# A change to a kernel

A Trainium2 kernel in Tile. Each change is traced through the code before it is run; then its result is given, and at the end why.

## The inputs

From the reference program:

~~~python
D_MODEL = 1024
BATCH = 1
SEQ = 512
DEPTH = 2
N_EVEN = (DEPTH + 1) // 2
N_ODD = DEPTH // 2
D_FF = 2816
POOL_WINDOWS = (2, 4, 8, 16)
POOL_GROUPS = len(POOL_WINDOWS)
POOL_DIM = D_MODEL // 2
POOL_GROUP_DIM = POOL_DIM // POOL_GROUPS
MLA_HEADS = 8
QK_NOPE_DIM = D_MODEL // 16
QK_ROPE_DIM = D_MODEL // 32
QK_HEAD_DIM = QK_NOPE_DIM + QK_ROPE_DIM
V_HEAD_DIM = D_MODEL // 16
Q_LORA_RANK = 3 * D_MODEL // 8
KV_LORA_RANK = D_MODEL // 4
ROPE_THETA = 10000.0
Q_BLOCK = 128
MIX_IN_EVEN = POOL_DIM + Q_LORA_RANK + KV_LORA_RANK + QK_ROPE_DIM
MIX_OUT_EVEN = POOL_DIM + MLA_HEADS * V_HEAD_DIM
CONV_DIM = D_MODEL
CONV_WIDTH = 3
NORM_EPS = 1e-6
kernel_name = "hybrid_pool_mla_shortconv_macaron"
_drawn_inputs = setup_inputs
def setup_inputs(seed: int = 0) -> dict:
    key = jax.random.key(seed)
    ks = iter(jax.random.split(key, 32))
    def dense(shape, fan_in):
        return jax.random.normal(next(ks), shape, jnp.float32) * (fan_in ** -0.5)
    def gain(shape):
        return 1.0 + 0.05 * jax.random.normal(next(ks), shape, jnp.float32)
    return {
        "x": jax.random.normal(next(ks), (BATCH, SEQ, D_MODEL), jnp.float32),
        "ffn1_norm": gain((DEPTH, D_MODEL)),
        "ffn1_w_gate": dense((DEPTH, D_MODEL, D_FF), D_MODEL),
        "ffn1_w_up": dense((DEPTH, D_MODEL, D_FF), D_MODEL),
        "ffn1_w_down": dense((DEPTH, D_FF, D_MODEL), D_FF),
        "mix_norm": gain((DEPTH, D_MODEL)),
        "ffn2_norm": gain((DEPTH, D_MODEL)),
        "ffn2_w_gate": dense((DEPTH, D_MODEL, D_FF), D_MODEL),
        "ffn2_w_up": dense((DEPTH, D_MODEL, D_FF), D_MODEL),
        "ffn2_w_down": dense((DEPTH, D_FF, D_MODEL), D_FF),
        "a_w_in": dense((N_EVEN, D_MODEL, MIX_IN_EVEN), D_MODEL),
        "a_q_a_norm": gain((N_EVEN, Q_LORA_RANK)),
        "a_w_q_up": dense((N_EVEN, Q_LORA_RANK, MLA_HEADS * QK_HEAD_DIM), Q_LORA_RANK),
        "a_kv_a_norm": gain((N_EVEN, KV_LORA_RANK)),
        "a_w_kv_up": dense((N_EVEN, KV_LORA_RANK, MLA_HEADS * (QK_NOPE_DIM + V_HEAD_DIM)), KV_LORA_RANK),
        "a_q_head_norm": gain((N_EVEN, QK_HEAD_DIM)),
        "a_k_head_norm": gain((N_EVEN, QK_HEAD_DIM)),
        "a_w_pool": dense((N_EVEN, POOL_GROUPS, POOL_GROUP_DIM, POOL_GROUP_DIM), POOL_GROUP_DIM),
        "a_pool_scale": gain((N_EVEN, POOL_DIM)),
        "a_w_out": dense((N_EVEN, MIX_OUT_EVEN, D_MODEL), MIX_OUT_EVEN),
        "c_w_in": dense((N_ODD, D_MODEL, 3 * CONV_DIM), D_MODEL),
        "c_conv_w": dense((N_ODD, CONV_WIDTH, CONV_DIM), CONV_WIDTH),
        "c_w_out": dense((N_ODD, CONV_DIM, D_MODEL), CONV_DIM),
    }
def setup_inputs(seed=0):
    import zlib
    import numpy as np
    out = dict(_drawn_inputs(seed))
    spreads = {}
    factors = {'a_q_a_norm': 8.0,
     'a_kv_a_norm': 5.918,
     'a_q_head_norm': 8.0,
     'a_k_head_norm': 8.0,
     'ffn2_norm': 7.751,
     'a_pool_scale': 7.855}
    for name, (base, spread) in spreads.items():
        noise = np.random.default_rng([zlib.crc32(name.encode()), seed]).standard_normal(out[name].shape)
        drawn = base * np.exp(spread * noise) if base else spread * noise
        out[name] = __import__('jax').numpy.asarray(drawn.astype(out[name].dtype))
    for name, factor in factors.items():
        out[name] = (out[name] * factor).astype(out[name].dtype)
    return out
~~~

## The kernel

This version passes the check below.

~~~python
from contextlib import ExitStack
import numpy as np
import concourse.bass as bass
import concourse.tile as tile
from concourse import mybir
from concourse._compat import with_exitstack
from concourse.masks import make_identity
F32 = mybir.dt.float32
F32R = mybir.dt.float32r
AF = mybir.ActivationFunctionType
ALU = mybir.AluOpType
AX = mybir.AxisListType
P = 128
D = 1024
T = 512
FF = 2816
NK = D // P
NF = FF // P
NT = T // P
EPS = 1e-6
H = 8
DN = 64
DR = 32
DQK = DN + DR
DV = 64
QL = 384
KVL = 256
WINDOWS = (2, 4, 8, 16)
SCALE = DQK ** -0.5
CH = 1024
NP = NF // 2
HT = T // 2
GROUPS = ((0, 4), (4, 8), (8, 11))
MASKED = -3.0e38
@with_exitstack
def trunk(ctx: ExitStack, tc: tile.TileContext, a, out):
    nc = tc.nc
    const = ctx.enter_context(tc.tile_pool(name="const", bufs=1))
    xp = ctx.enter_context(tc.tile_pool(name="xp", bufs=1))
    wp = ctx.enter_context(tc.tile_pool(name="wp", bufs=3))
    hx = ctx.enter_context(tc.tile_pool(name="hx", bufs=4))
    tp = ctx.enter_context(tc.tile_pool(name="tp", bufs=2))
    sp = ctx.enter_context(tc.tile_pool(name="sp", bufs=2))
    pp = ctx.enter_context(tc.tile_pool(name="pp", bufs=6, space=bass.MemoryType.PSUM))
    def bank(tag="bank", bufs=None):
        return pp.tile([P, 512], F32, tag=tag, name=tag, bufs=bufs)
    def held():
        return bank("held", 2)
    xt = xp.tile([P, NK, T], F32, tag="x", name="x")
    x = [xt[:, k] for k in range(NK)]
    gains = const.tile([P, 6, NK], F32, name="gains")
    nc.scalar.dma_start(out=gains, in_=a["gains"])
    ones = const.tile([P, 2], F32, name="ones")
    nc.vector.memset(ones, 1.0)
    eps = const.tile([P, 1], F32, name="eps")
    nc.vector.memset(eps, EPS)
    ident = const.tile([P, P], F32, name="ident")
    make_identity(nc, ident)
    RAW = 3
    now = [0, None]
    def split(raw, hi, lo):
        nc.scalar.copy(hi, raw)
        nc.vector.tensor_sub(lo, raw, hi.bitcast(F32))
    def raw_tile(name="raw"):
        return wp.tile([P, CH], F32, tag="raw", name=name, bufs=RAW)
    class Chunk:
        turn = 0
        def __init__(self, src, n):
            self.src, self.n = src, n
        def load(self):
            self.raw = raw_tile()
            nc.sync.dma_start(out=self.raw[:, :self.n], in_=self.src)
        def halves(self):
            hi = wp.tile([P, CH], F32R, tag="whi", name="whi")
            lo = wp.tile([P, CH], F32R, tag="wlo", name="wlo")
            split(self.raw[:, :self.n], hi[:, :self.n], lo[:, :self.n])
            return hi, lo
    class Seven(Chunk):
        def __init__(self, unit, step, srcs, n, turn):
            self.unit, self.step, self.srcs, self.n, self.turn = unit, step, srcs, n, turn
        def get(self, q, tag=None):
            t = now[1].tile([P, CH], F32, tag=tag, name=tag, bufs=2) if tag else raw_tile(f"a{q}")
            nc.sync.dma_start(out=t[:, :self.n], in_=self.srcs[q])
            return t[:, :self.n]
        def add(self, tag, q):
            nc.gpsimd.dma_start(out=self.unit[tag], in_=self.srcs[q], accum_op=ALU.add)
        def load(self):
            u, step = self.unit, self.step
            if step == "P5":
                u["sto"] = self.get(2, "sto")
                self.add("sto", 3)
            elif step == "P1":
                u["ar"] = self.get(0, "ar")
            elif step in ("P2", "P4"):
                u[step] = self.get({"P2": 1, "P4": 3}[step])
        def halves(self):
            tag = {"P1": "ar", "P7": "ar", "P2": "P2", "P4": "P4"}.get(self.step, "sto")
            self.raw = self.unit[tag]
            res = super().halves()
            if self.step in ("P1", "P5", "P6"):
                self.add(tag, {"P1": 2, "P5": 0, "P6": 1}[self.step])
            return res
    def seven(srcs, n, turn):
        unit = {}
        return {s: Seven(unit, s, srcs, n, turn) for s in ("P1", "P6", "P5", "P7", "P2", "P3", "P4")}
    def staggered(kinds, full):
        order = [(0, "P5"), (0, "P1")]
        for i, kind in enumerate(kinds):
            if i == full + 1:
                order += [(i, s) for s in ("P1", "P5", "P2", "P6")]
                order += [(i + 1, "P5"), (i, "P7"), (i + 1, "P1"), (i, "P3"), (i, "P4")]
            else:
                order += [(i, s) for s in ("P6", "P2", "P7")]
                if i + 1 == len(kinds) or i == full:
                    order += [(i, "P3"), (i, "P4")]
                else:
                    order += [(i + 1, "P5"), (i, "P3"), (i + 1, "P1"), (i, "P4")]
        return order
    chunks = []
    plans = {}
    for l in range(2):
        for f in ("ffn1", "ffn2"):
            if f == "ffn2":
                if l == 0:
                    chunks += [Chunk(a["a_lat"][j], CH) for j in range(5)]
                    chunks += [Chunk(a["a_kr"], NK * DR)]
                    chunks += [Chunk(a["a_u"][j], CH) for j in reversed(range(4))]
                    chunks += [Chunk(a["a_w_out"][j, :, :CH // 2], CH // 2) for j in range(NK)]
                    chunks += [Chunk(a["a_w_out"][j, :, CH // 2:], CH // 2) for j in range(NK)]
                else:
                    for j in range(NK):
                        chunks += [Chunk(a["c_w_in"][s * NK + j], CH) for s in (1, 2, 0)]
                    chunks += [Chunk(a["c_w_out"][j], CH) for j in range(NK)]
            gu = a[f + "_w_gu"][l]
            turn = len(plans) + 1
            chunks += [Chunk(gu[0, q], CH) for q in (0, 2, 1, 3)]
            what = []
            for gi, (p0, p1) in enumerate(GROUPS):
                last = gi + 1 == len(GROUPS)
                what += [("gu", p) for p in range(max(p0, 1), p1 + 1 - last) if ("gu", p) not in what]
                what += [("down", (gi, e)) for e in range(2)]
            units = []
            for kind, p in what:
                if kind == "gu":
                    units.append(seven([gu[p, q] for q in range(4)], CH, turn))
                else:
                    gi, e = p
                    p0, p1 = GROUPS[gi]
                    n = 2 * (p1 - p0) * P
                    w = a[f"{f}_w_down{gi}"][l]
                    units.append(seven([w[e, q] for q in range(4)], n, turn))
            order = staggered([k for k, _ in what], max(j for j, (k, _) in enumerate(what) if k == "gu"))
            plans[l, f] = what, order
            chunks += [units[i][s] for i, s in order]
    ready = []
    loaded = [0]
    used = [0]
    def weights(ahead=3, fetched=6):
        i = used[0]
        used[0] += 1
        while len(ready) < min(i + ahead, len(chunks)):
            while (loaded[0] < min(max(len(ready) + 1, i + fetched), len(chunks))
                   and chunks[loaded[0]].turn <= now[0]):
                chunks[loaded[0]].load()
                loaded[0] += 1
            ready.append(chunks[len(ready)].halves())
        return ready[i]
    def mm3(ps, wh, wl, ah, al, start, stop):
        nc.tensor.matmul(ps, wh, ah, start=start, stop=False)
        nc.tensor.matmul(ps, wh, al, start=False, stop=False)
        nc.tensor.matmul(ps, wl, ah, start=False, stop=stop)
    def column(ps, w, act, first=True, last=True):
        wh, wl = w
        for k, (ah, al) in enumerate(act):
            s = slice(k * P, (k + 1) * P)
            mm3(ps, wh[:, s], wl[:, s], ah, al, first and k == 0, last and k == len(act) - 1)
    xs = [None] * NK
    class Norm:
        acc = None
        late = []
    def scaled(k, which):
        g = gains[:, which, k:k + 1]
        if k % 2 == 0:
            Norm.tile = hx.tile([P, 4 * T + 64], F32R, tag="hx", name=f"xs{k}")
        xh, xl = (Norm.tile[:, c * T:(c + 1) * T] for c in (k % 2, 2 + k % 2))
        nc.scalar.activation(xh, x[k], AF.Copy, scale=g)
        nc.vector.scalar_tensor_tensor(xl, x[k], g, xh.bitcast(F32), ALU.mult, ALU.subtract)
        xs[k] = (xh, xl)
    def squares(k):
        sq = tp.tile([P, T], F32, tag="sq", name="sq")
        nc.scalar.activation(sq, x[k], AF.Square)
        if k >= NK - 2:
            Norm.late.append(sq)
        elif k == 0:
            Norm.acc = tp.tile([P, T], F32, tag="acc", name="acc", bufs=1)
            nc.gpsimd.tensor_copy(Norm.acc, sq)
        else:
            nc.gpsimd.tensor_add(Norm.acc, Norm.acc, sq)
    def norm_in(k, which):
        if k == 4:
            d = sp.tile([P, 1], F32, tag="nvs", name="d")
            nc.scalar.activation(d, eps, AF.Sqrt)
        squares(k)
        scaled(k, which)
    def begin():
        half = CH // 2
        c = chunks[0]
        raw = raw_tile()
        hi = wp.tile([P, CH], F32R, tag="whi", name="whi")
        lo = wp.tile([P, CH], F32R, tag="wlo", name="wlo")
        ready.append((hi, lo))
        loaded[0] = 1
        def w(e):
            src, r, h, o = (t.rearrange("p (s c) -> p s c", s=2)[:, :, e * half // 2:(e + 1) * half // 2]
                            for t in (c.src, raw, hi, lo))
            nc.sync.dma_start(out=r, in_=src)
            return lambda: split(r, h, o)
        def load(k):
            nc.sync.dma_start(out=x[k], in_=a["x"][k])
            return lambda: scaled(k, 0)
        idle = tp.tile([P, T], mybir.dt.bfloat16, tag="sq", name="idle")
        nc.vector.memset(idle, 0.0)
        warm = held()
        for _ in range(10):
            nc.tensor.matmul(warm, idle[:, :P], idle, start=True, stop=True)
        for f in [w(0), load(0), load(1), w(1), load(2), load(3)]:
            f()
        later = [load(k) for k in range(4, NK)]
        for k in range(4):
            squares(k)
        for k, f in enumerate(later):
            f()
            squares(4 + k)
    def rsqrt(v, n, tag):
        s = sp.tile([P, n], F32, tag=tag + "s", name="s")
        nc.scalar.activation(s, v, AF.Sqrt)
        r0 = sp.tile([P, n], F32, tag=tag + "r", name="r0")
        nc.vector.reciprocal(r0, s)
        c = sp.tile([P, n], F32, tag=tag + "c", name="c")
        nc.vector.tensor_mul(c, r0, r0)
        nc.vector.tensor_mul(c, c, v)
        nc.vector.tensor_scalar(c, c, -0.5, 1.5, ALU.mult, ALU.add)
        r = sp.tile([P, n], F32, tag=tag, name="r")
        nc.vector.tensor_mul(r, r0, c)
        return r
    def token_sums(ps, acc):
        for i in range(NT):
            nc.tensor.matmul(ps[:, 2 * i:2 * i + 2], acc[:, i * P:(i + 1) * P], ones,
                             start=True, stop=True)
    def norm_columns():
        ps = held()
        for sq in Norm.late:
            nc.vector.tensor_add(Norm.acc, Norm.acc, sq)
        Norm.late.clear()
        token_sums(ps, Norm.acc)
        v = sp.tile([P, NT], F32, tag="nv", name="nv")
        nc.vector.tensor_scalar(v, ps[:, 0:2 * NT:2], 1.0 / D, EPS, ALU.mult, ALU.add)
        return rsqrt(v, NT, "n")
    def norm_rows(r):
        rb = tp.tile([P, NT, P], F32, tag="sq", name="rb")
        nc.vector.tensor_copy(rb, r.unsqueeze(2).broadcast_to([P, NT, P]))
        ps = held()
        for i in range(NT):
            nc.tensor.matmul(ps[:, i * P:(i + 1) * P], rb[:, i, :], ident, start=True, stop=True)
        R = tp.tile([P, T], F32, tag="R", name="R", bufs=1)
        nc.scalar.copy(R, ps)
        return R, ps
    def ffn(l, f, which, after, first=False):
        what, order = plans[l, f]
        with ExitStack() as es:
            fp = es.enter_context(tc.tile_pool(name="fp", bufs=1))
            now[:] = now[0] + 1, fp
            fac = {b: fp.tile([P, 2, 4, HT], F32R, tag=f"f{b}", name=f"f{b}")
                   for b in ("B11", "T1", "N2", "B21", "T3", "N22", "T4")}
            right = {"P1": "B11", "P5": "T1", "P6": "N2", "P2": "B21", "P7": "T3", "P3": "N22", "P4": "T4"}
            def eight():
                return fp.tile([P, 8, HT], F32, tag="hz", name="hz")
            if first:
                begin()
            banks = [bank() for _ in range(4)]
            def quarter(outs, k0, start, stop, between=None):
                hi, lo = weights()
                for e, ps in enumerate(outs):
                    if e and between:
                        between()
                    for i in range(4):
                        s = slice((4 * e + i) * P, (4 * e + i + 1) * P)
                        mm3(ps, hi[:, s], lo[:, s], *xs[k0 + i], start and i == 0, stop and i == 3)
            quarter(banks[0:2], 0, True, False)
            rows = []
            norm = lambda: rows.extend(norm_rows(norm_columns()))
            quarter(banks[2:4], 0, True, False, None if first else norm)
            if first:
                norm()
            R, Rp = rows
            with tc.tile_pool(name="np", bufs=1) as np_:
                xn = [np_.tile([P, 4, T], F32, tag=f"xn{e}", name=f"xn{e}") for e in range(2)]
                def normal(e):
                    for i in range(4):
                        k = 4 * e + i
                        nc.vector.scalar_tensor_tensor(xn[e][:, i], x[k], gains[:, which, k:k + 1], R if e else Rp,
                                                       ALU.mult, ALU.mult)
                def factor(b, v, sign=1.0):
                    hi, lo = fac[b][:, 0], fac[b][:, 1]
                    if sign > 0:
                        split(v, hi, lo)
                    else:
                        nc.scalar.mul(hi, v, -1.0)
                        nc.vector.scalar_tensor_tensor(lo, v, -1.0, hi.bitcast(F32), ALU.mult, ALU.subtract)
                normal(0)
                b11, b12 = xn[0][:, :, :HT], xn[0][:, :, HT:]
                b21, b22 = xn[1][:, :, :HT], xn[1][:, :, HT:]
                factor("B11", b11)
                hz = eight()
                t1, t3 = hz[:, :4], hz[:, 4:]
                nc.vector.tensor_sub(t1, b12, b11)
                factor("T1", t1)
                normal(1)
                nc.vector.tensor_sub(t1, t1, b22)
                factor("N2", t1)
                factor("B21", b21)
                nc.vector.tensor_sub(t3, b22, b12)
                factor("T3", t3)
                factor("N22", b22, -1.0)
                nc.vector.scalar_tensor_tensor(t1, t1, -1.0, b21, ALU.mult, ALU.subtract)
                factor("T4", t1)
            quarter(banks[0:2], 4, False, True)
            quarter(banks[2:4], 4, False, True)
            hy = es.enter_context(tc.tile_pool(name="hy", bufs=5))
            hfac, four = {}, {}
            home = ({"B11": (0, 0), "N2": (0, 2), "N22": (1, 0), "B21": (1, 2)},
                    {"N22": (1, 1), "B11": (2, 0), "N2": (2, 2), "B21": (3, 0)},
                    {"B11": (3, 2), "N2": (4, 0), "B21": (4, 2), "N22": (5, 0)},
                    {"N22": (5, 1), "B11": (5, 2), "N2": (6, 0), "B21": (6, 2)})
            def put(p, names, src):
                j, c = home[p % 4][names[0]]
                j += 7 * (p // 4)
                if j not in four:
                    if j in (0, 1, 2, 7, 9, 10, 14):
                        t = hx.tile([P, 4 * T + 64], F32R, tag="hx", name="hh")[:, 48:48 + 4 * T]
                    else:
                        t = hy.tile([P, 4 * T], F32R, tag="hy", name="hh")
                    four[j] = t.rearrange("p (c f t) -> p c f t", c=2, f=4)
                v = four[j][:, :, c:c + len(names)]
                split(src, v[:, 0], v[:, 1])
                hfac.setdefault(p, {}).update({b: (v[:, 0, i], v[:, 1, i]) for i, b in enumerate(names)})
            B12, N22, B11, T1, N2, T3, B21, T4 = range(8)
            def blocks(p, hz, rest):
                if not rest:
                    nc.vector.tensor_sub(hz[:, T1], hz[:, B12], hz[:, B11])
                    nc.vector.tensor_add(hz[:, N2], hz[:, T1], hz[:, N22])
                    nc.vector.scalar_tensor_tensor(hz[:, T3], hz[:, N22], -1.0, hz[:, B12], ALU.mult, ALU.subtract)
                    if p % 4 < 2:
                        put(p, ("B11", "T1", "N2", "T3"), hz[:, B11:T3 + 1])
                    else:
                        put(p, ("B11", "T1"), hz[:, B11:T1 + 1])
                        put(p, ("N2", "T3"), hz[:, N2:T3 + 1])
                    put(p, ("N22",), hz[:, N22:N22 + 1])
                else:
                    nc.vector.scalar_tensor_tensor(hz[:, T4], hz[:, N2], -1.0, hz[:, B21], ALU.mult, ALU.subtract)
                    put(p, ("B21", "T4"), hz[:, B21:T4 + 1])
            hz = eight()
            for e in range(2):
                g, u = banks[2 * e:2 * e + 2]
                t = tp.tile([P, T], F32, tag="t", name="t")
                nc.vector.tensor_mul(t, g, R)
                nc.scalar.activation(t, t, AF.Silu)
                v = tp.tile([P, T], F32, tag="t", name="v")
                nc.vector.tensor_mul(v, u, R)
                if e == 0:
                    nc.vector.tensor_mul(hz[:, B11], v[:, :HT], t[:, :HT])
                    nc.vector.tensor_mul(hz[:, B12], v[:, HT:], t[:, HT:])
                else:
                    nc.vector.tensor_mul(hz[:, B21], v[:, :HT], t[:, :HT])
                    nc.vector.scalar_tensor_tensor(hz[:, N22], v[:, HT:], -1.0, t[:, HT:], ALU.mult, ALU.mult)
            live = {}
            def product(ps, e, w, acts, fresh):
                hi, lo = w
                for k, (ah, al) in enumerate(acts):
                    s = slice((e * len(acts) + k) * P, (e * len(acts) + k + 1) * P)
                    o = ps[:, e * HT:(e + 1) * HT]
                    last = e == 1 and k == len(acts) - 1
                    for i, (w_, a_) in enumerate(((hi, ah), (hi, al), (lo, ah))):
                        nc.tensor.matmul(o, w_[:, s], a_, start=fresh and e == 0 and k == 0 and i == 0,
                                         stop=last and i == 2, skip_group_check=True)
            def copied(ps, name):
                c = tp.tile([P, T], F32, tag="acc", name=name, bufs=1) if name == "x1" else \
                    fp.tile([P, T], F32, tag=name, name=name)
                nc.scalar.copy(c, ps)
                return c
            def gated(c, h, sign=1.0):
                nc.scalar.activation(c[:, :HT], c[:, :HT], AF.Silu)
                if sign > 0:
                    nc.vector.tensor_mul(h, c[:, HT:], c[:, :HT])
                else:
                    nc.vector.scalar_tensor_tensor(h, c[:, HT:], -1.0, c[:, :HT], ALU.mult, ALU.mult)
            def summed(name="c"):
                return tp.tile([P, T], F32, tag="t", name=name)
            def gate_up(i, p, s):
                u = live.setdefault(i, {})
                if s == "P2":
                    u["hz"] = eight()
                if s in ("P1", "P5", "P2"):
                    u[{"P1": "X", "P5": "Y", "P2": "Z"}[s]] = bank()
                ps = u["Z" if s == "P2" else "Y" if s in ("P5", "P3") else "X"]
                w = weights()
                b = fac[right[s]]
                for e in range(2):
                    product(ps, e, w, [(b[:, 0, k], b[:, 1, k]) for k in range(4)], s in ("P1", "P5", "P2"))
                hz = u.get("hz")
                if s == "P1":
                    u["x1"] = copied(ps, "x1")
                elif s == "P6":
                    u["x2"] = copied(ps, "x2")
                elif s == "P2":
                    c = summed()
                    nc.vector.tensor_add(c, u["Z"], u["x1"])
                    gated(c, hz[:, B11])
                elif s == "P7":
                    x3 = copied(ps, "x1")
                    c = summed()
                    nc.vector.tensor_sub(c, u["Y"], x3)
                    gated(c, hz[:, N22], -1.0)
                elif s == "P3":
                    c = summed()
                    nc.vector.scalar_tensor_tensor(c, u["Y"], -1.0, u["x2"], ALU.mult, ALU.add)
                    gated(c, hz[:, B12])
                    blocks(p, hz, False)
                elif s == "P4":
                    c = summed()
                    nc.scalar.activation(c[:, :HT], u["X"][:, :HT], AF.Silu, scale=-1.0)
                    nc.vector.scalar_tensor_tensor(hz[:, B21], u["X"][:, HT:], -1.0, c[:, :HT], ALU.mult, ALU.mult)
                    blocks(p, hz, True)
            def down(i, p, s):
                gi, e0 = p
                p0, p1 = GROUPS[gi]
                u = live.setdefault(i, {})
                if s in ("P1", "P5", "P2"):
                    u[{"P1": "X", "P5": "Y", "P2": "Z"}[s]] = bank()
                ps = u["Z" if s == "P2" else "Y" if s in ("P5", "P3") else "X"]
                w = weights()
                for e in range(2):
                    product(ps, e, w, [hfac[q][right[s]] for q in range(p0, p1)], s in ("P1", "P5", "P2"))
                o11, o12, o21, o22 = (xt[:, 4 * e0 + 2 * i2:4 * e0 + 2 * i2 + 2, j * HT:(j + 1) * HT]
                                      for i2 in range(2) for j in range(2))
                v = ps.rearrange("p (e t) -> p e t", t=HT)
                def add(o, sign):
                    nc.vector.scalar_tensor_tensor(o, v, 0.5 * sign, o, ALU.mult, ALU.add)
                add({"P1": o11, "P2": o11, "P6": o12, "P3": o12, "P7": o22, "P5": o22, "P4": o21}[s],
                    -1.0 if s in ("P7", "P3", "P4") else 1.0)
                if gi == len(GROUPS) - 1 and s == "P4":
                    for k in range(4 * e0, 4 * e0 + 4):
                        after(k)
            for n, (i, s) in enumerate(order):
                if n == 3:
                    blocks(0, hz, False)
                    blocks(0, hz, True)
                kind, p = what[i]
                (gate_up if kind == "gu" else down)(i, p, s)
    def store(m):
        (nc.sync if m % 2 else nc.scalar).dma_start(out=out[m], in_=x[m])
    def even_mixer(after):
        with ExitStack() as es:
            mp = es.enter_context(tc.tile_pool(name="mp", bufs=1))
            def one(shape, name, dt=F32):
                return mp.tile(shape, dt, tag=name, name=name)
            pcol = one([P, 4], "pcol")
            lcol = one([P, 5], "lcol")
            qcol = one([DQK, 2], "qcol")
            rcnt = one([P, 56], "rcnt")[:, :16]
            mask = one([P, P], "mask")
            nc.scalar.dma_start(out=pcol, in_=a["a_pool_scale"])
            nc.scalar.dma_start(out=lcol, in_=a["a_lat_gain"])
            nc.vector.memset(qcol, 1.0)
            nc.scalar.dma_start(out=qcol[0:DN, :], in_=a["a_head_gain_nope"])
            nc.scalar.dma_start(out=rcnt, in_=a["rcnt"].partition_broadcast(P))
            nc.gpsimd.memset(mask, 0.0)
            nc.gpsimd.affine_select(out=mask, in_=mask, compare_op=ALU.is_ge, fill=MASKED,
                                    base=0, pattern=[[-1, P]], channel_multiplier=1)
            qn = one([P, NT, H, DQK], "qn")
            kn = one([P, NT, H, DQK], "kn")
            vh = one([P, NT, H * DV], "vh", F32R)
            vl = one([P, NT, H * DV], "vl", F32R)
            with tc.tile_pool(name="ap", bufs=1) as ap:
                def apt(shape, name, dt=F32):
                    return ap.tile(shape, dt, tag=name, name=name)
                rope = apt([P, 2, NT, DR], "rope")
                rgain = apt([P, 2, DR], "rgain")
                nc.scalar.dma_start(out=rope, in_=a["rope"])
                nc.scalar.dma_start(out=rgain, in_=a["a_head_gain_rope"].partition_broadcast(P))
                CS = apt([P, 2, 2, NT, DR], "CS")
                for w in range(2):
                    for c in range(2):
                        nc.gpsimd.tensor_mul(CS[:, w, c], rope[:, c],
                                             rgain[:, w].unsqueeze(1).broadcast_to([P, NT, DR]))
                wq = []
                lat, accs = [], []
                for j in range(5):
                    n = H * DQK if j < 3 else H * (DN + DV)
                    raw = raw_tile()
                    nc.sync.dma_start(out=raw[:, :n], in_=a["a_w_q_up"][j] if j < 3 else a["a_w_kv_up"][j - 3])
                    z = bank()
                    column(z, weights(), xs)
                    hi = ap.tile([P, n], F32R, tag=f"uph{j}", name=f"uph{j}")
                    lo = ap.tile([P, n], F32R, tag=f"upl{j}", name=f"upl{j}")
                    split(raw[:, :n], hi, lo)
                    wq.append((hi, lo))
                    if j == 0:
                        r = norm_columns()
                    if j == 1:
                        R, _ = norm_rows(r)
                    zh = ap.tile([P, T], F32R, tag=f"zh{j}", name=f"zh{j}")
                    zl = ap.tile([P, T], F32R, tag=f"zl{j}", name=f"zl{j}")
                    g = lcol[:, j:j + 1]
                    nc.scalar.activation(zh, z, AF.Copy, scale=g)
                    nc.vector.scalar_tensor_tensor(zl, z, g, zh.bitcast(F32), ALU.mult, ALU.subtract)
                    lat.append((zh, zl))
                    if j in (0, 3):
                        acc = (tp if j == 0 else ap).tile([P, T], F32, tag="acc", name="lacc", bufs=1)
                        nc.scalar.activation(acc, z, AF.Square)
                        accs.append(acc)
                    else:
                        sq = tp.tile([P, T], F32, tag="sq", name="sq")
                        nc.scalar.activation(sq, z, AF.Square)
                        nc.gpsimd.tensor_add(accs[-1], accs[-1], sq)
                wh, wl = weights()
                zk = held()
                for k in range(NK):
                    w = slice(k * DR, (k + 1) * DR)
                    mm3(zk[:DR], wh[:, w], wl[:, w], *xs[k], k == 0, k == NK - 1)
                krT = apt([DR, T], "krT")
                nc.scalar.copy(krT, zk[:DR])
                zr = held()
                for i in range(NT):
                    nc.tensor.transpose(zr[:, i * DR:(i + 1) * DR], krT[:, i * P:(i + 1) * P], ident[:DR, :DR])
                kr = apt([P, NT, DR], "kr")
                ksum = apt([P, NT], "ksum")
                for i in range(NT):
                    sq = tp.tile([P, T], F32, tag="sq", name="sq")
                    o = zr[:, i * DR:(i + 1) * DR]
                    nc.scalar.activation(kr[:, i], o, AF.Copy, scale=r[:, i:i + 1])
                    nc.scalar.activation(sq[:, :DR], o, AF.Square, scale=r[:, i:i + 1],
                                         accum_out=ksum[:, i:i + 1])
                def rotate(eng, dst, src, w, shape, cs):
                    ta = ap.tile([P, H * DR], F32, tag="ra", name="ra", bufs=2)[:, :shape[1] * DR]
                    tb = ap.tile([P, H * DR], F32, tag="rbt", name="rbt", bufs=2)[:, :shape[1] * DR]
                    ta = ta.rearrange("p (h d) -> p h d", d=DR)
                    tb = tb.rearrange("p (h d) -> p h d", d=DR)
                    c, s = cs
                    eng.tensor_mul(ta, src, c)
                    eng.tensor_mul(tb, src, s)
                    hd = DR // 2
                    eng.tensor_sub(dst[:, :, 0:hd], ta[:, :, 0:hd], tb[:, :, hd:DR])
                    eng.tensor_add(dst[:, :, hd:DR], ta[:, :, hd:DR], tb[:, :, 0:hd])
                krot = apt([P, NT, DR], "krot")
                rotate(nc.gpsimd, krot, kr, 1, [P, NT, DR], (CS[:, 1, 0], CS[:, 1, 1]))
                ps = bank()
                token_sums(ps[:, 0:8], accs[0])
                token_sums(ps[:, 8:16], accs[1])
                r2 = sp.tile([P, NT], F32, tag="r2", name="r2")
                nc.vector.tensor_mul(r2, r, r)
                v = sp.tile([P, 2, NT], F32, tag="lv", name="lv")
                for w, n in ((0, QL), (1, KVL)):
                    nc.vector.scalar_tensor_tensor(v[:, w], ps[:, 8 * w:8 * w + 8:2], 1.0 / n, r2,
                                                   ALU.mult, ALU.mult)
                v = v.rearrange("p a b -> p (a b)")
                nc.vector.tensor_scalar(v, v, EPS, None, ALU.add)
                rl = rsqrt(v, 2 * NT, "l")
                sc = apt([P, 2, NT], "sc")
                nc.vector.tensor_mul(sc, rl.rearrange("p (a b) -> p a b", b=NT),
                                     r.unsqueeze(1).broadcast_to([P, 2, NT]))
                for i in range(NT):
                    s = slice(i * P, (i + 1) * P)
                    sq_i, skv_i = sc[:, 0, i:i + 1], sc[:, 1, i:i + 1]
                    qps = [bank(), bank()]
                    kps = [held(), bank()]
                    for hf in range(2):
                        o = qps[hf][:, :384]
                        c = slice(hf * 384, (hf + 1) * 384)
                        for k in range(3):
                            hi, lo = wq[k]
                            zh, zl = lat[k]
                            nc.tensor.matmul(o, zh[:, s], hi[:, c], start=k == 0, stop=False)
                            nc.tensor.matmul(o, zl[:, s], hi[:, c], start=False, stop=False)
                            nc.tensor.matmul(o, zh[:, s], lo[:, c], start=False, stop=k == 2)
                    for hf in range(2):
                        o = kps[hf]
                        c = slice(hf * 512, (hf + 1) * 512)
                        for k in range(2):
                            hi, lo = wq[3 + k]
                            zh, zl = lat[3 + k]
                            nc.tensor.matmul(o, zh[:, s], hi[:, c], start=k == 0, stop=False)
                            nc.tensor.matmul(o, zl[:, s], hi[:, c], start=False, stop=False)
                            nc.tensor.matmul(o, zh[:, s], lo[:, c], start=False, stop=k == 1)
                    m = sp.tile([P, 2, H], F32, tag="hm", name="hm")
                    for hf in range(2):
                        sq = tp.tile([P, T], F32, tag="sq", name="sq")
                        nc.scalar.activation(sq[:, :384], qps[hf][:, :384], AF.Square, scale=sq_i)
                        nc.vector.reduce_sum(m[:, 0, hf * 4:hf * 4 + 4],
                                             sq[:, :384].rearrange("p (h d) -> p h d", d=DQK), axis=AX.X)
                    sq = tp.tile([P, T], F32, tag="sq", name="sq")
                    nc.scalar.activation(sq, kps[0], AF.Square, scale=skv_i)
                    nc.vector.reduce_sum(m[:, 1], sq.rearrange("p (h d) -> p h d", d=DN), axis=AX.X)
                    nc.vector.tensor_scalar(m[:, 1], m[:, 1], ksum[:, i:i + 1], None, ALU.add)
                    m2 = m.rearrange("p a b -> p (a b)")
                    nc.vector.tensor_scalar(m2, m2, 1.0 / DQK, EPS, ALU.mult, ALU.add)
                    f = rsqrt(m2, 2 * H, "h")
                    F = sp.tile([P, 2, H], F32, tag="hF", name="hF")
                    nc.vector.tensor_scalar(F[:, 0], f[:, 0:H], sq_i, SCALE, ALU.mult, ALU.mult)
                    nc.vector.tensor_scalar(F[:, 1], f[:, H:2 * H], skv_i, None, ALU.mult)
                    for hf in range(2):
                        hs4 = slice(hf * 4, hf * 4 + 4)
                        nc.vector.tensor_mul(qn[:, i, hs4], qps[hf][:, :384].rearrange("p (h d) -> p h d", d=DQK),
                                             F[:, 0, hs4].unsqueeze(2).broadcast_to([P, 4, DQK]))
                    nc.vector.tensor_mul(kn[:, i, :, 0:DN], kps[0].rearrange("p (h d) -> p h d", d=DN),
                                         F[:, 1].unsqueeze(2).broadcast_to([P, H, DN]))
                    nc.gpsimd.tensor_mul(kn[:, i, :, DN:DQK],
                                         krot[:, i].unsqueeze(1).broadcast_to([P, H, DR]),
                                         f[:, H:2 * H].unsqueeze(2).broadcast_to([P, H, DR]))
                    rotate(nc.gpsimd, qn[:, i, :, DN:DQK], qn[:, i, :, DN:DQK], 0, [P, H, DR],
                           tuple(CS[:, 0, c, i].unsqueeze(1).broadcast_to([P, H, DR]) for c in range(2)))
                    nc.scalar.activation(vh[:, i], kps[1], AF.Copy, scale=skv_i)
                    nc.vector.scalar_tensor_tensor(vl[:, i], kps[1], skv_i, vh[:, i].bitcast(F32),
                                                   ALU.mult, ALU.subtract)
            cp = es.enter_context(tc.tile_pool(name="cp", bufs=1))
            mix = []
            for j in range(8):
                mix.append((cp.tile([P, T], F32R, tag=f"mh{j}", name=f"mh{j}"),
                            cp.tile([P, T], F32R, tag=f"ml{j}", name=f"ml{j}")))
            probs = [[cp.tile([P, 2 * (b + 1), 256], F32R, tag=f"p{b}{e}", name=f"p{b}{e}") for e in "hl"]
                     for b in range(2)]
            for b in range(2):
                for t in probs[b]:
                    nc.vector.memset(t[:, 2 * b + 1, 0:P].bitcast(F32), 0.0)
            raw = raw_tile()
            nc.sync.dma_start(out=raw[:, :4 * P], in_=a["a_w_pool"])
            wph, wpl = (cp.tile([P, 4 * P], F32R, tag=f"wp{e}", name=f"wp{e}") for e in range(2))
            split(raw[:, :4 * P], wph, wpl)
            def pooling():
                pooled = {}
                later = []
                def mapped(gi):
                    z = bank()
                    s = slice(gi * P, (gi + 1) * P)
                    mm3(z, wph[:, s], wpl[:, s], *pooled.pop(gi), True, True)
                    g = pcol[:, gi:gi + 1]
                    nc.scalar.activation(mix[gi][0], z, AF.Copy, scale=g)
                    nc.vector.scalar_tensor_tensor(mix[gi][1], z, g, mix[gi][0].bitcast(F32),
                                                   ALU.mult, ALU.subtract)
                def window(z, win):
                    u = tp.tile([P, T], F32, tag="t", name="u")
                    nc.vector.tensor_mul(u, z, R)
                    cur = u
                    step = 1
                    while step < win:
                        nxt = tp.tile([P, T], F32, tag="sq", name="pw")
                        nc.gpsimd.tensor_copy(nxt[:, :step], cur[:, :step])
                        nc.gpsimd.tensor_add(nxt[:, step:], cur[:, step:], cur[:, :T - step])
                        cur = nxt
                        step *= 2
                    e = win - 1
                    po = cp.tile([P, T], F32, tag="hf", name="po", bufs=2)
                    nc.gpsimd.tensor_mul(po[:, :e], cur[:, :e], rcnt[:, :e])
                    nc.gpsimd.tensor_sub(po[:, :e], po[:, :e], u[:, :e])
                    return u, cur, po, e
                def means(gi, u, cur, po, e):
                    nc.vector.scalar_tensor_tensor(po[:, e:], cur[:, e:], 1.0 / (e + 1), u[:, e:],
                                                   ALU.mult, ALU.subtract)
                    pooled[gi] = mix[6 + gi % 2]
                    split(po, *pooled[gi])
                for gi in reversed(range(len(WINDOWS))):
                    z = bank()
                    wh, wl = weights()
                    for k0 in range(0, NK, 2):
                        for k in (k0, k0 + 1):
                            s = slice(k * P, (k + 1) * P)
                            mm3(z, wh[:, s], wl[:, s], *xs[k], k == 0, k == NK - 1)
                        if k0 == 2 and gi < 2:
                            means(*later.pop(0))
                        if k0 == 6:
                            if gi < 2:
                                mapped(gi + 2)
                            later.append((gi, *window(z, WINDOWS[gi])))
                        yield
                open_y = {}
                def part(m, k0):
                    if k0:
                        open_y[m] = bank(), weights()
                    y, w = open_y[m]
                    column(y, [v[:, k0 * P:(k0 + 2) * P] for v in w], mix[k0:k0 + 2], k0 == 2, k0 == 0)
                    if not k0:
                        nc.vector.tensor_add(x[m], x[m], y)
                order = [(0, 2), (1, 2), (2, 2), (0, 0), (1, 0), (2, 0)]
                order += [(m, k0) for m in range(3, NK) for k0 in (2, 0)]
                means(*later.pop(0))
                yield
                mapped(1)
                for m, k0 in order:
                    if (m, k0) == (1, 2):
                        means(*later.pop())
                    if (m, k0) == (2, 2):
                        mapped(0)
                    part(m, k0)
                    yield
            qk = {}
            def heads_in(h):
                res = []
                for w, src in ((0, qn), (1, kn)):
                    ps = bank()
                    for i in range(NT):
                        nc.tensor.transpose(ps[:DQK, i * P:(i + 1) * P], src[:, i, h, :], ident)
                    hi = cp.tile([DQK, T], F32R, tag=f"qh{w}", name=f"qh{w}", bufs=2)
                    lo = cp.tile([DQK, T], F32R, tag=f"ql{w}", name=f"ql{w}", bufs=2)
                    g = qcol[:, w:w + 1]
                    nc.scalar.activation(hi, ps[:DQK], AF.Copy, scale=g)
                    nc.vector.scalar_tensor_tensor(lo, ps[:DQK], g, hi.bitcast(F32), ALU.mult, ALU.subtract)
                    res.append((hi, lo))
                qk[h] = res
            def scores(n):
                h, i = divmod(n, NT)
                if n == 0:
                    heads_in(0)
                if i == 1 and h + 1 < H:
                    heads_in(h + 1)
                (qh, ql), (kh, kl) = qk[h]
                s = slice(i * P, (i + 1) * P)
                w = (i + 1) * P
                c = slice(0, max(w, 256))
                ps = bank()
                nc.tensor.matmul(ps[:, c], qh[:, s], kh[:, c], start=True, stop=False)
                nc.tensor.matmul(ps[:, c], qh[:, s], kl[:, c], start=False, stop=False)
                nc.tensor.matmul(ps[:, c], ql[:, s], kh[:, c], start=False, stop=True)
                nc.vector.tensor_add(ps[:, s], ps[:, s], mask)
                nm = sp.tile([P, 1], F32, tag="nm", name="nm")
                nc.vector.reduce_max(nm, ps[:, :w], axis=AX.X, negate=True)
                p = cp.tile([P, T], F32, tag="p", name="p", bufs=3)
                sm = sp.tile([P, 1], F32, tag="sm", name="sm")
                nc.scalar.activation(p[:, :w], ps[:, :w], AF.Exp, bias=nm, accum_out=sm)
                return p, sm, w
            def normalise(p, sm, w):
                rs = sp.tile([P, 1], F32, tag="rs", name="rs")
                nc.vector.reciprocal(rs, sm)
                nc.vector.tensor_scalar(p[:, :w], p[:, :w], rs, None, ALU.mult)
            def turned(n, p, w):
                h, i = divmod(n, NT)
                nb = i + 1
                ps = bank()
                for kt in range(nb):
                    nc.tensor.transpose(ps[:, kt * P:(kt + 1) * P], p[:, kt * P:(kt + 1) * P], ident)
                hi, lo = probs[i // 2]
                c = slice((i % 2) * P, (i % 2 + 1) * P)
                src = ps[:, :w].rearrange("p (k q) -> p k q", q=P)
                nc.scalar.copy(hi[:, :nb, c], src)
                nc.vector.tensor_sub(lo[:, :nb, c], src, hi[:, :nb, c].bitcast(F32))
            def values(n):
                h, i = divmod(n, NT)
                if i % 2 == 0:
                    return
                nb = i + 1
                hi, lo = probs[i // 2]
                pair = h // 2
                d = slice(pair * P, (pair + 1) * P)
                if i == 1:
                    out_ps[h] = held()
                o = out_ps[h][:, (i // 2) * 256:(i // 2 + 1) * 256]
                for kt in range(nb):
                    mm3(o, vh[:, kt, d], vl[:, kt, d], hi[:, kt], lo[:, kt], kt == 0, kt == nb - 1)
                if i == 3:
                    rows = slice((h % 2) * DV, (h % 2 + 1) * DV)
                    mh, ml = mix[4 + pair]
                    nc.scalar.copy(mh[rows], out_ps[h][rows])
                    nc.vector.tensor_sub(ml[rows], out_ps[h][rows], mh[rows].bitcast(F32))
            out_ps = {}
            fill = pooling()
            live = {}
            N = H * NT
            for _ in range(6):
                next(fill)
            for n in range(N + 3):
                with tc.high_priority(200):
                    if n < N:
                        live[n] = scores(n)
                    if 0 <= n - 1 < N:
                        normalise(*live[n - 1])
                    if 0 <= n - 2 < N:
                        p, _, w = live.pop(n - 2)
                        turned(n - 2, p, w)
                    if n >= 3:
                        values(n - 3)
                next(fill, None)
            for _ in fill:
                pass
            for m in range(NK):
                y = bank()
                column(y, weights(), mix[4:])
                nc.vector.tensor_add(x[m], x[m], y)
                after(m)
    def odd_mixer(after):
        with tc.tile_pool(name="op", bufs=1) as op:
            cw = op.tile([P, 10, NK], F32, tag="cw", name="cw")[:, :3]
            nc.scalar.dma_start(out=cw, in_=a["c_conv_w"])
            vs = []
            for j in range(NK):
                gc = bank()
                column(gc, weights(), xs)
                if j == 0:
                    r = norm_columns()
                hh = bank()
                column(hh, weights(), xs)
                if j == 0:
                    R, _ = norm_rows(r)
                    R2 = op.tile([P, T], F32, tag="Rh", name="R2", bufs=1)
                    nc.vector.tensor_mul(R2, R, R)
                gb = bank()
                column(gb, weights(), xs)
                u = tp.tile([P, T], F32, tag="t", name="u")
                nc.vector.tensor_mul(u, gc, R2)
                nc.vector.tensor_mul(u, hh, u)
                y = op.tile([P, T], F32, tag="hf", name="y", bufs=2)
                nc.vector.tensor_scalar(y, u, cw[:, 2, j:j + 1], None, ALU.mult)
                for s in (1, 2):
                    nc.vector.scalar_tensor_tensor(y[:, s:], u[:, :T - s], cw[:, 2 - s, j:j + 1], y[:, s:],
                                                   ALU.mult, ALU.add)
                b = tp.tile([P, T], F32, tag="sq", name="b")
                nc.vector.tensor_mul(b, gb, R)
                nc.vector.tensor_mul(b, b, y)
                vh = op.tile([P, T], F32R, tag=f"vh{j}", name=f"vh{j}")
                vl = op.tile([P, T], F32R, tag=f"vl{j}", name=f"vl{j}")
                split(b, vh, vl)
                vs.append((vh, vl))
            for m in range(NK):
                y = bank()
                column(y, weights(), vs)
                nc.vector.tensor_add(x[m], x[m], y)
                after(m)
    ffn(0, "ffn1", 0, lambda m: norm_in(m, 1), True)
    even_mixer(lambda m: norm_in(m, 2))
    ffn(0, "ffn2", 2, lambda m: norm_in(m, 3))
    ffn(1, "ffn1", 3, lambda m: norm_in(m, 4))
    odd_mixer(lambda m: norm_in(m, 5))
    ffn(1, "ffn2", 5, store)
def _layout(i):
    def blocks(w, axis_out):
        k, n = w.shape[-2:]
        lead = w.shape[:-2]
        w = w.reshape(*lead, k // P, P, n // P, P)
        d = len(lead)
        w = w.transpose(*range(d), d + 2, d + 1, d, d + 3)
        return np.ascontiguousarray(w.reshape(*lead, n // P, P, k))
    def cols(v):
        v = v.reshape(*v.shape[:-1], v.shape[-1] // P, P)
        return np.ascontiguousarray(np.moveaxis(v, -1, 0))
    o = {"x": np.ascontiguousarray(i["x"][0].T).reshape(NK, P, T)}
    f1, mx, f2 = i["ffn1_norm"], i["mix_norm"], i["ffn2_norm"]
    o["gains"] = cols(np.stack([f1[0], mx[0], f2[0], f1[1], mx[1], f2[1]]))
    for f in ("ffn1", "ffn2"):
        gu = np.stack([i[f"{f}_w_gate"], i[f"{f}_w_up"]], 1).reshape(2, 2, 2, 4, P, 2, NP, P)
        o[f"{f}_w_gu"] = np.ascontiguousarray(gu.transpose(0, 6, 5, 2, 4, 1, 3, 7)).reshape(2, NP, 4, P, CH)
        d = i[f"{f}_w_down"].reshape(2, 2, NP, P, 2, 2, 2, P)
        for gi, (p0, p1) in enumerate(GROUPS):
            w = np.ascontiguousarray(d[:, :, p0:p1].transpose(0, 4, 5, 1, 3, 6, 2, 7))
            o[f"{f}_w_down{gi}"] = w.reshape(2, 2, 4, P, 2 * (p1 - p0) * P)
    w = i["a_w_in"][0]
    o["a_u"] = blocks(w[:, :512], 0)
    o["a_lat"] = blocks(w[:, 512:512 + QL + KVL], 0)
    o["a_kr"] = np.ascontiguousarray(w[:, 512 + QL + KVL:].reshape(NK, P, DR).transpose(1, 0, 2)).reshape(P, NK * DR)
    o["a_w_q_up"] = i["a_w_q_up"][0].reshape(3, P, H * DQK)
    kv = i["a_w_kv_up"][0].reshape(2, P, H, 2, DN)
    o["a_w_kv_up"] = np.ascontiguousarray(kv.transpose(0, 1, 3, 2, 4)).reshape(2, P, H * (DN + DV))
    o["a_lat_gain"] = cols(np.concatenate([i["a_q_a_norm"][0], i["a_kv_a_norm"][0]]))
    qk = np.stack([i["a_q_head_norm"][0], i["a_k_head_norm"][0]])
    o["a_head_gain_nope"] = np.ascontiguousarray(qk[:, :DN].T)
    o["a_head_gain_rope"] = np.ascontiguousarray(qk[:, DN:])
    o["a_w_pool"] = np.ascontiguousarray(i["a_w_pool"][0].transpose(1, 0, 2)).reshape(P, 4 * P)
    o["a_pool_scale"] = cols(i["a_pool_scale"][0])
    o["a_w_out"] = blocks(i["a_w_out"][0], 0)
    o["c_w_in"] = blocks(i["c_w_in"][0], 0)
    o["c_w_out"] = blocks(i["c_w_out"][0], 0)
    o["c_conv_w"] = cols(i["c_conv_w"][0])
    inv = np.float32(10000.0) ** (-np.arange(0, DR, 2, dtype=np.float32) / np.float32(DR))
    ang = np.arange(T, dtype=np.float32)[:, None] * inv[None, :]
    cs = np.stack([np.cos(ang), np.sin(ang)]).astype(np.float32)
    cs = np.concatenate([cs, cs], axis=-1).reshape(2, NT, P, DR)
    o["rope"] = np.ascontiguousarray(cs.transpose(2, 0, 1, 3))
    o["rcnt"] = (1.0 / np.arange(1, 17)).astype(np.float32)
    return o
def kernel(**inputs):
    import concourse.bacc as bacc
    from concourse.bass_utils import run_bass_kernel_spmd
    nc = bacc.Bacc("TRN2", target_bir_lowering=False, num_devices=1, dynamic_dma_scratch_size=1024)
    arrays, aps = {}, {}
    for name, v in _layout({k: np.asarray(v) for k, v in inputs.items()}).items():
        arrays[f"in_{name}"] = v
        aps[name] = nc.dram_tensor(f"in_{name}", v.shape, mybir.dt.from_np(v.dtype), kind="ExternalInput").ap()
    out = nc.dram_tensor("out_0", (NK, P, T), F32, kind="ExternalOutput").ap()
    with tile.TileContext(nc) as tc:
        trunk(tc, aps, out)
    r = run_bass_kernel_spmd(nc, [arrays], core_ids=[0])
    y = r.results[0]["out_0"]
    return np.ascontiguousarray(y.reshape(D, T).T).reshape(1, T, D)
~~~

## The check

Each version is built for the chip and then run in the instruction-level simulator with its race detector on. The run must end, and the outputs must be finite and agree with the reference within bounds. A version can fail by a data race, a semaphore race, a deadlock, NaN or inf, wrong values, a read of memory that it has not written, or a refusal by the build. The simulator fills memory that was never written with NaN and refuses most reads of bytes that still belong to an earlier tile. Tile gives a tile its slot at its first write; tiles of one tag take their slots in the order in which the code first writes them, while other ready work may be reordered; a deadlock over slots is found when the kernel is built.

## Change 1, to the kernel above

~~~diff
--- before.py
+++ after.py
@@ -291,7 +291,7 @@
             norm = lambda: rows.extend(norm_rows(norm_columns()))
             quarter(banks[2:4], 0, True, False, None if first else norm)
             if first:
-                norm()
+                quarter(banks[0:2], 4, False, True, norm)
             R, Rp = rows
             with tc.tile_pool(name="np", bufs=1) as np_:
                 xn = [np_.tile([P, 4, T], F32, tag=f"xn{e}", name=f"xn{e}") for e in range(2)]
@@ -319,12 +319,16 @@
                 nc.vector.tensor_sub(t1, t1, b22)
                 factor("N2", t1)
                 factor("B21", b21)
-                nc.vector.tensor_sub(t3, b22, b12)
+                nc.scalar.mul(t3, b12, -1.0)
+                nc.gpsimd.dma_start(out=t3, in_=b22, accum_op=ALU.add)
+                nc.scalar.mul(b21, b21, -1.0)
+                nc.gpsimd.dma_start(out=b21, in_=b11, accum_op=ALU.add)
+                nc.gpsimd.dma_start(out=b21, in_=t3, accum_op=ALU.add)
+                factor("N22", b22, -1.0)
                 factor("T3", t3)
-                factor("N22", b22, -1.0)
-                nc.vector.scalar_tensor_tensor(t1, t1, -1.0, b21, ALU.mult, ALU.subtract)
-                factor("T4", t1)
-            quarter(banks[0:2], 4, False, True)
+                factor("T4", b21)
+            if not first:
+                quarter(banks[0:2], 4, False, True)
             quarter(banks[2:4], 4, False, True)
             hy = es.enter_context(tc.tile_pool(name="hy", bufs=5))
             hfac, four = {}, {}
~~~

### Trace

1. The diff, in order.
 - Hunk 1: with `first`, `norm()` after the second quarter becomes `quarter(banks[0:2], 4, False, True, norm)`. It touches banks 0 and 1, `xs[4..7]`, weight chunk 2, tag "held", and tags "sq" and "R".
 - Hunk 2a: `t3` is built by `nc.scalar.mul(t3, b12, -1.0)` and an accumulating DMA from `b22`.
 - Hunk 2b: `b21` is negated in place, then receives accumulating DMAs from `b11` and `t3`. `factor("N22")` moves ahead of `factor("T3")`, and `factor("T4")` reads `b21` instead of `t1`.
 - Hunk 2c: the later `quarter(banks[0:2], 4, ...)` runs only when `first` is false.

2. Is the weight order kept? The chunks are `gu[0, q]` for q = 0, 2, 1, 3. With `first`, the calls take chunk 0 for banks 0:2 at k0=0, chunk 1 for banks 2:4 at k0=0, chunk 2 for banks 0:2 at k0=4, then chunk 3 for banks 2:4 at k0=4. Without `first`, the same four calls run in the same order. Each bank pair gets each k half once. `start` is true only at each bank's first matmul and `stop` only at its last. This closes.

3. Are `xs[4..7]` written before the moved quarter? `begin()` runs `later = [load(k) for k in range(4, NK)]`, and each `f()` calls `scaled(k, 0)`, which sets `xs[k]` for k = 4..7. Both halves exist before the first quarter is traced.

4. Does `norm` inside the quarter disturb the open groups? It runs at e=1: bank 0 has received its last matmul, bank 1 has an open group, and the norm matmuls go to `held()` banks. The Trainium skill's PSUM page states that a first matmul clears bits in its own 2 KiB bank only. Bank 1 keeps its bits, so its k0=4 matmuls add. `rows` is filled once, since the second quarter got `None`, so `R, Rp = rows` unpacks two items. "held" has 2 slots: `warm`, the column sums, then the row broadcast in `warm`'s slot, free after the ten warm matmuls.

5. Does `weights()` for chunk 2, now ahead of the norm, starve a slot? At i=0, `ready` grows from 1 to 3 and loads run to index 5, so P5 and P1 of unit 0 are loaded into `fp` tags "sto" and "ar". At i=1, chunk 3 gets halves in chunk 0's slot. At i=2, chunk 4 (P5) gets halves; "whi" has 3 slots, so it takes chunk 1's, released by the second quarter's matmuls, already traced. Loads then reach 7: P6 loads nothing and P2 takes a "raw" slot. Its predecessor three back, chunk 1, was already split. `add("sto", 0)` waits only for chunk 4's split. None of these waits for the norm. The two `Norm.late` squares hold both "sq" slots; nothing in `weights()` asks for "sq", and `norm_columns` reads them before `rb` takes one. No cycle.

6. Is the algebra kept? T3 was b22 - b12; now t3 = -b12, then += b22, the same. For T4, after N2 t1 = b12 - b11 - b22, and the old line gave -t1 - b21 = b11 + b22 - b12 - b21. Now b21 becomes -b21, then + b11, then + (b22 - b12): b11 - b21 + b22 - b12. Equal up to fp32 rounding. Trial values b11=1, b12=2, b21=3, b22=5 give old T4 = 1+5-2-3 = 1 and new -3+1+3 = 1.

7. Does an overwritten value still have a reader? The original b21 is read by `factor("B21", b21)`, both the ScalarE copy and the VectorE subtraction, traced before the in-place negation. No later line inside the pool wants the original. t1 holds N2's value and is no longer altered. b22 and b11 are only read. The negation must wait for the VectorE subtraction; both name the same tile `xn[1]`, so the tracked dependency holds it.

8. Are the DMAs legal? Their operands are all fp32 SBUF views of [128, 4, 256]. `accum_op` is issued from `nc.gpsimd`, the engine that the Trainium skill's DMA page requires for accumulation, with no cast. In `b21`, later dims step 512 elements inside the 4 x 512 element row, so no step crosses a partition and no run leaves the tile. The destination names no element twice: four runs of 256 at pitch 512. b22's runs start at 256, disjoint from b21's.

9. Do the descriptors fit the small ring? Each DMA has 128 x 4 = 512 runs of 1 KiB, that is 32 data descriptors plus one completion on each of 16 engines. With 1024 bytes of scratch per partition, 16-byte descriptors and 16 partitions per ring, 1024 descriptors fit, against about 528. The exact builder bound is not printed; the count does not exceed what the lines give.

10. Can two accumulations lose an update? The DMA page warns that accumulates on the same bytes need a completion wait, since one queue does not order them. `b21 += b11` and `b21 += t3` are adjacent on the Pool queue. Both write `b21`, so the tile history records write after write and the second waits for the first's full increment. The second also reads `t3`, written by the accumulating DMA from `b22`, again a recorded dependency. `factor("T3")` only reads t3, which may overlap that read. `factor("T4", b21)` reads after the last accumulate.

11. Do the released spaces wait for the DMAs? Closing `np` frees `xn`, and `hy` comes later; the release depends on all accessors, DMAs included. The next `eight()` reuses the one "hz" slot only after the readers of t1 and t3, the last DMA among them. The Pool queue's earlier weight accumulates wait only for loads and splits, none of which need T4. No growth in space.

12. Forecast: no fault is certain on any traced line. The riskiest access is `nc.gpsimd.dma_start(out=b21, in_=t3, accum_op=ALU.add)` behind another accumulate on the same bytes; it closes through the tracked write to `b21` and the read of `t3`. The remaining doubt is the builder's handling of SBUF-to-SBUF strided accumulates. A pass is expected.

Verdict before the run: it passes the check (chance of passing: 82 in 100).

### Result

The version was refused by the build.

~~~text
ValueError: This dma_start needs 65 read and 33 write descriptors per DMA engine (16 in use): one per contiguous run of the last dimension (two reads per run, because it accumulates), plus one for the semaphore. On the nc.gpsimd queue each engine's descriptor ring holds 63 (dynamic_dma_scratch_size / 16 - 1). Split it into several dma_starts, or make the runs longer. Too many descriptors (out, then in_) for APs hz_316 and xn1_309 with shapes [128, 4, 256] and [128, 4, 256]; aps [[2048, 128], [256, 4], [1, 256]] and [[2048, 128], [512, 4], [1, 256]]
  Generated at kernel.py:323
  line 900, in kernel: with tile.TileContext(nc) as tc:
~~~

## Trying a fix

The message refuses the accumulate into `hz_316` (`t3`) from `xn1_309` (`b22`): 65 read and 33 write descriptors per engine against a ring of 63, from `dynamic_dma_scratch_size=1024` as 1024 / 16 - 1. Each view has 128 x 4 runs of 256 elements, 32 runs per engine. An accumulate reads twice per run, so 2 x 32 + 1 = 65 reads and 32 + 1 = 33 writes. Change 1's line `nc.gpsimd.dma_start(out=t3, in_=b22, accum_op=ALU.add)` set it off; step 9 counted one read per run and a far larger ring. The two accumulates into `b21` have the same four runs and the same slip. A repair must bring each DMA to 63 or less. Splitting dimension 1 in halves does so for all three without enlarging the scratch; `Seven.add` has one run per partition and needs only 17 reads.

~~~diff
--- before.py
+++ after.py
@@ -321,8 +321,9 @@
                 factor("B21", b21)
                 nc.scalar.mul(t3, b12, -1.0)
-                nc.gpsimd.dma_start(out=t3, in_=b22, accum_op=ALU.add)
                 nc.scalar.mul(b21, b21, -1.0)
-                nc.gpsimd.dma_start(out=b21, in_=b11, accum_op=ALU.add)
-                nc.gpsimd.dma_start(out=b21, in_=t3, accum_op=ALU.add)
+                for c in (slice(0, 2), slice(2, 4)):
+                    nc.gpsimd.dma_start(out=t3[:, c], in_=b22[:, c], accum_op=ALU.add)
+                    nc.gpsimd.dma_start(out=b21[:, c], in_=b11[:, c], accum_op=ALU.add)
+                    nc.gpsimd.dma_start(out=b21[:, c], in_=t3[:, c], accum_op=ALU.add)
                 factor("N22", b22, -1.0)
                 factor("T3", t3)
~~~

Each half has 128 x 2 runs, 16 per engine: 33 reads and 17 writes, both under 63. The halves are disjoint, and within a half the accumulates into `b21` stay ordered by the tracked writes, with the read of `t3` behind its own accumulate. No tile is added. The new risk is six DMAs per call instead of three, sharing the ring with the weight accumulates; a hidden ordering fault in the moved quarter is less likely. Chance of passing: 85 in 100.

The patched version passed the check.

The run confirms that halves fit the ring and that outputs agree with the reference; it was not run on a chip. The patch cures the fault and keeps every part of the change, with six accumulating DMAs per `ffn` call for three. It writes no wait of its own beyond those that Tile derives from the tiles, and both accumulates into `b21` are mended too. The try said that step 9 counted "a far larger ring", which overstates it: 1024 descriptors over 16 engines are 64 for each, against the 63 of the message, so the slip that decided was the single read per run. The moved quarter passed only together with them, so no run tested it alone.

## Why change 1 failed

The rule comes from the message and holds for each DMA by itself: on the `nc.gpsimd` queue one engine's descriptor ring has to hold all of that DMA's reads, and likewise its writes, with the one for the semaphore. For an accumulate the reads decide, since they are double the runs.

Before the change `t3` and T4 were built on VectorE, which uses no descriptors, and the accumulates in `Seven.add` wrote rows that are one contiguous run per partition.

On a chip. The build refuses this version, so no program exists and nothing reaches a chip.

The trace in hindsight. Step 9 went wrong. It visited the right place and closed it with "1024 descriptors fit, against about 528". It counted one read per run, although an accumulate must also read its destination; the Trainium skill's page on DMA says that it reads the destination first and writes it later.

Doubling the data reads gives 1040 over 16 engines, which already exceeds the step's own total of 1024. The step also compared a pooled total where one engine's ring decides; here the runs are spread evenly, so that alone changed little. The views, the `accum_op` and the constant 1024 were all printed. The exact capacity with its minus one is stated only by the message, but 65 exceeds 1024 / 16 = 64 as well.

Step 8 found the four runs per partition, yet judged only their placement. Step 12 left a doubt about "strided accumulates" without recounting them. No second fault showed; the patched version keeps the moved quarter and the algebra checked in steps 2 to 7.

To carry over. When a change adds a DMA on the GpSimd queue, count the contiguous runs of the last dimension per engine, double the reads if it accumulates, add one to the reads and one to the writes for the semaphore, and compare each count with `dynamic_dma_scratch_size / 16 - 1` for one engine's ring rather than with a pooled total.
